# A change to a kernel

A Trainium2 kernel in Tile for eight cores. Each change is traced through the code before it is run; then its result is given, and at the end why.

## The inputs

From the reference program:

~~~python
D_MODEL = 1024
BATCH = 1
SEQ = 256
DEPTH = 2
PLE_DIM = 256
D_FF = 2816
D_RNN = D_MODEL
RNN_BLOCKS = 16
RNN_BW = D_RNN // RNN_BLOCKS
CONV_W = 4
RG_C = 8.0
N_HEADS = 8
HEAD_DIM = 128
D_ATTN = N_HEADS * HEAD_DIM
Q_BLOCK = 128
N_IN = 2 * D_RNN + 3 * D_ATTN + N_HEADS + 2 * D_MODEL
EPS = 1e-6
kernel_name = "hybrid_rglru_fox_macaron_ple"
_drawn_inputs = setup_float32
def setup_float32(seed: int = 0) -> dict:
    key = jax.random.key(0)
    ks = jax.random.split(key, 32)
    f32 = jnp.float32
    def nrm(k, shape, fan_in):
        return jax.random.normal(k, shape, f32) * (fan_in ** -0.5)
    def gain(k, shape):
        return 1.0 + 0.05 * jax.random.normal(k, shape, f32)
    def small(k, shape):
        return 0.02 * jax.random.normal(k, shape, f32)
    a_c = jax.random.uniform(ks[12], (DEPTH, D_RNN), f32, 0.9, 0.999)
    s = a_c ** (1.0 / RG_C)
    rg_lambda = jnp.log(s) - jnp.log1p(-s)
    return {
        "x": jax.random.normal(ks[0], (BATCH, SEQ, D_MODEL), f32),
        "p": jax.random.normal(ks[1], (DEPTH, BATCH, SEQ, PLE_DIM), f32),
        "ffn1_norm": gain(ks[2], (DEPTH, D_MODEL)),
        "ffn1_w_in": nrm(ks[3], (DEPTH, D_MODEL, 2 * D_FF), D_MODEL),
        "ffn1_w_out": nrm(ks[4], (DEPTH, D_FF, D_MODEL), D_FF),
        "mix_norm": gain(ks[5], (DEPTH, D_MODEL)),
        "w_in": nrm(ks[6], (DEPTH, D_MODEL, N_IN), D_MODEL),
        "merge_b": small(ks[7], (DEPTH, 2 * D_MODEL)),
        "conv_w": nrm(ks[8], (DEPTH, CONV_W, D_RNN), CONV_W),
        "conv_b": small(ks[9], (DEPTH, D_RNN)),
        "rg_wa": nrm(ks[10], (DEPTH, RNN_BLOCKS, RNN_BW, RNN_BW), RNN_BW),
        "rg_ba": small(ks[11], (DEPTH, D_RNN)),
        "rg_wx": nrm(ks[13], (DEPTH, RNN_BLOCKS, RNN_BW, RNN_BW), RNN_BW),
        "rg_bx": small(ks[14], (DEPTH, D_RNN)),
        "rg_lambda": rg_lambda,
        "f_b": jax.random.uniform(ks[15], (DEPTH, N_HEADS), f32, 1.0, 4.0),
        "q_norm": gain(ks[16], (DEPTH, HEAD_DIM)),
        "k_norm": gain(ks[17], (DEPTH, HEAD_DIM)),
        "w_rnn_out": nrm(ks[18], (DEPTH, D_RNN, D_MODEL), D_RNN),
        "w_attn_out": nrm(ks[19], (DEPTH, D_ATTN, D_MODEL), D_ATTN),
        "w_o": nrm(ks[20], (DEPTH, D_MODEL, D_MODEL), D_MODEL),
        "ffn2_norm": gain(ks[21], (DEPTH, D_MODEL)),
        "ffn2_w_in": nrm(ks[22], (DEPTH, D_MODEL, 2 * D_FF), D_MODEL),
        "ffn2_w_out": nrm(ks[23], (DEPTH, D_FF, D_MODEL), D_FF),
        "ple_norm": gain(ks[24], (DEPTH, D_MODEL)),
        "ple_w_gate": nrm(ks[25], (DEPTH, D_MODEL, D_MODEL), D_MODEL),
        "ple_b_gate": small(ks[26], (DEPTH, D_MODEL)),
        "ple_w_proj": nrm(ks[27], (DEPTH, PLE_DIM, D_MODEL), PLE_DIM),
        "final_norm": gain(ks[28], (D_MODEL,)),
    }
def setup_float32(seed=0):
    import zlib
    import numpy as np
    out = dict(_drawn_inputs(seed))
    spreads = {}
    factors = {'merge_b': 8.0,
     'rg_ba': 24.377,
     'rg_bx': 8.0,
     'q_norm': 6.325,
     'k_norm': 7.063,
     'ple_norm': 5.034,
     'ple_b_gate': 8.0}
    for name, (base, spread) in spreads.items():
        noise = np.random.default_rng([zlib.crc32(name.encode()), seed]).standard_normal(out[name].shape)
        drawn = base * np.exp(spread * noise) if base else spread * noise
        out[name] = __import__('jax').numpy.asarray(drawn.astype(out[name].dtype))
    for name, factor in factors.items():
        out[name] = (out[name] * factor).astype(out[name].dtype)
    return out
def setup_inputs():
    return {k: jnp.asarray(v).astype(jnp.bfloat16) for k, v in setup_float32(0).items()}
~~~

## The kernel

This version passes the check below. Parts that the changes do not touch are left out, as marked.

~~~python
from contextlib import nullcontext
from concourse import mybir
import concourse.bass as bass
from concourse import masks
BF = mybir.dt.bfloat16
HF = mybir.dt.float16
F32 = mybir.dt.float32
ACTF = mybir.ActivationFunctionType
ALU = mybir.AluOpType
AX = mybir.AxisListType
SH = ("core_a", "core_b", "hbm")
# ... lines 12 to 22 stand in the diff
        "ple_w_gate": (None, None, SH),
        "ple_w_proj": (None, None, SH),
        "conv_w": (None, None, SH),
        "conv_b": last,
        "rg_ba": last,
        "rg_bx": last,
        "rg_lambda": last,
        "rg_wa": (None, SH, None, None),
        "rg_wx": (None, SH, None, None),
# ... lines 32 to 34 left out
def kernel(tc, ins, outs):
    nc = tc.nc
    V, S, PE, G = nc.vector, nc.scalar, nc.tensor, nc.gpsimd
# ... lines 38 to 40 left out
    with (
        tc.sbuf_pool(name="const", bufs=1) as cp,
        tc.sbuf_pool(name="wts", bufs=1) as wp,
        tc.sbuf_pool(name="work", bufs=2) as wk,
        tc.sbuf_pool(name="xch", bufs=2) as xp,
        tc.sbuf_pool(name="xch1", bufs=1) as xq,
        tc.psum_pool(name="big", bufs=4) as pbig,
        tc.psum_pool(name="sm", bufs=3) as psm,
        tc.psum_pool(name="idle", bufs=1) as pidle,
    ):
# ... lines 51 to 53 left out
        def ld(dst, src):
            i = nc.sync.dma_start(out=dst, in_=src)
            if len(loads) >= window[0]:
                tc.add_manual_dep(
                    i.ins, loads[-window[0]].ins.name,
                    mybir.DependencyInfo(mybir.DependencyClass.Sync, mybir.DependencyReason.DATA),
                    reason="pace loads")
            loads.append(i)
        identf = cp.tile([128, 128], F32, name="identf")
        masks.make_identity(nc, identf[:])
        ident = cp.tile([128, 128], BF, name="ident")
        V.tensor_copy(ident[:], identf[:])
        maskf = cp.tile([128, 128], F32, name="maskf")
        masks.make_causal_mask(nc, maskf[:], mask_val=-1e30)
        cmask = cp.tile([128, 128], BF, name="cmask")
        V.tensor_copy(cmask[:], maskf[:])
        negUf = cp.tile([128, 128], F32, name="negUf")
        masks.make_upper_triangular(nc, negUf[:], val=-1.0)
        negU = cp.tile([128, 128], HF, name="negU")
        V.tensor_copy(negU[:], negUf[:])
        posL = cp.tile([128, 128], HF, name="posL")
        V.tensor_scalar(posL[:], negUf[:], 1.0, None, op0=ALU.add)
        gfill = cp.tile([128, 512], BF, name="gfill")
# ... lines 77 to 82 stand in the diff
        xown = cp.tile([128, 2, 128], BF, name="xown")
        gx0 = cp.tile([128, 8], BF, name="gx0")
        qk2 = cp.tile([128, 2, 2, 128], BF, name="qk2")
        fb = cp.tile([128, 2], BF, name="fb")
        R_F1, R_MX, R_F2, R_PL, R_CB, R_BA, R_BX, R_LM, R_PB, R_MA, R_MB, R_CW, R_FN = 0, 2, 4, 6, 8, 10, 12, 14, 16, 18, 20, 22, 30
# ... lines 88 to 94 stand in the diff
                    ld(tin[l][:, :, s * 352:s * 352 + 256], srcs[s][:, :, 0:256])
                    if s == 0:
                        ld(xtok[:, 1, :], ins["x"][0, T:2 * T, :])
                for s in range(2):
                    ld(tin[l][:, :, s * 352 + 256:(s + 1) * 352], srcs[s][:, :, 256:352])
            else:
# ... lines 101 to 111 stand in the diff
                src = ins["w_in"][l, :, bass.ds(pid * n + c, n)].rearrange("(p a) n -> p a n", a=8)
                for q in range(0, 8, NJ[l]):
                    ld(win[l][:, q:q + NJ[l], o:o + n], src[:, q:q + NJ[l], :])
                if o == 256:
                    with nc.allow_non_contiguous_dma("forget gate column"):
                        ld(win[l][:, :, 384:385], ins["w_in"][l, :, bass.ds(pid + 5120, 1)].rearrange("(p a) n -> p a n", a=8))
            for lst, n in ((rgA, "rg_wa"), (rgX, "rg_wx")):
                t = wp.tile([128, 128], BF, name=f"{n}{l}")
                V.memset(t[:], 0.0)
                for b in range(2):
                    small(t[b * 64:(b + 1) * 64, b * 64:(b + 1) * 64], ins[n][l, b])
                lst[l] = t
            for lst, n in ((wr, "w_rnn_out"), (wa, "w_attn_out"), (wo, "w_o")):
                t = wp.tile([128, 8, 128], BF, name=f"{n}{l}")
                ld(t[:], ins[n][l].rearrange("(p a) n -> p a n", a=8))
                lst[l] = t
        def load_ple(l):
            pg[l] = wp.tile([128, 8, 128], BF, name=f"pg{l}")
            ld(pg[l][:], ins["ple_w_gate"][l].rearrange("(p a) n -> p a n", a=8))
            pp[l] = wp.tile([128, 2, 128], BF, name=f"ppw{l}")
            small(pp[l][:], ins["ple_w_proj"][l].rearrange("(p a) n -> p a n", a=2))
        S.dma_start(out=gx0[:], in_=ins["ffn1_norm"][0:1, :].rearrange("o (p j) -> (o p) j", j=8))
        ld(xtok[:, 0, :], ins["x"][0, 0:T, :])
        for r, n in ((R_CB, "conv_b"), (R_BA, "rg_ba"), (R_BX, "rg_bx"), (R_LM, "rg_lambda"), (R_PB, "ple_b_gate")):
            G.dma_start(out=prow[r:r + 2, :], in_=ins[n][:, :])
        G.dma_start(out=prow[R_CW:R_CW + 8, :], in_=ins["conv_w"].rearrange("l k c -> (l k) c"))
        window[0] = 4
        load_ffn(0, "ffn1", f1in, f1out, first=True)
        window[0] = 3
        small(xown[:], ins["x"][0, :, bass.ds(pid * 128, 128)].rearrange("(h p) c -> p h c", p=128))
        for r, n, o in ((R_F1, "ffn1_norm", 0), (R_MX, "mix_norm", 0), (R_F2, "ffn2_norm", 0), (R_PL, "ple_norm", 0), (R_MA, "merge_b", 0), (R_MB, "merge_b", 1024), (R_FN, "final_norm", 0)):
            if r == R_FN:
                small(prow[r:r + 1, :], ins[n][bass.ds(pid * 128, 128)].unsqueeze(0))
            else:
                small(prow[r:r + 2, :], ins[n][:, bass.ds(pid * 128 + o, 128)])
        for i, n in enumerate(("q_norm", "k_norm")):
            small(qk2[:, :, i, :], ins[n][:, :].unsqueeze(0).to_broadcast([128, 2, 128]))
# ... lines 149 to 157 stand in the diff
        load_mix(1)
        load_ffn(1, "ffn2", f2in, f2out)
        load_ple(1)
        identh = cp.tile([128, 128], HF, name="identh")
        V.tensor_copy(identh[:], identf[:])
        ones8 = cp.tile([8, 128], F32, name="ones8")
        V.memset(ones8[:], 1.0)
        onesc = cp.tile([128, 1], BF, name="onesc")
        V.memset(onesc[:], 1.0)
        par = cp.tile([128, 40], F32, name="par")
        npar = cp.tile([128, 40], F32, name="npar")
        sp = cp.tile([128, 2], F32, name="sp")
        sn = cp.tile([128, 2], F32, name="sn")
        c8 = cp.tile([128, 2], F32, name="c8")
        c16 = cp.tile([128, 2], F32, name="c16")
        cdiag = cp.tile([128, 8, 128], BF, name="cdiag")
        sel = cp.tile([128, 6, T], BF, name="sel")
        V.tensor_copy(sel[:], ident[:, R_CB:R_CB + 6].unsqueeze(2).to_broadcast([128, 6, T]))
        hpar = cp.tile([128, 40], F32, name="hpar")
        gq = cp.tile([128, 2, 128], F32, name="gq")
        fbf = cp.tile([128, 2], F32, name="fbf")
# ... lines 179 to 181 left out
        def params():
            pps = psm.tile([128, 128], BF, tag="sm", name="pps")
            PE.transpose(pps[:], prow[:], ident[:])
            V.tensor_copy(par[:], pps[:, 0:40])
            V.tensor_scalar(npar[:], par[:], -1.0, None, op0=ALU.mult)
# ... lines 187 to 200 left out
        def xfer(dst, src, stream, **pat):
            with tc.collective(replica_groups=GROUPS, shared_outs=[dst], sems=1, stream=stream) as cc:
                (recv,) = cc.sems
                with tc.issue_after(sent[-1]) if sent else nullcontext():
                    inc = cc.remote_dma_broadcast_einops(dst, src, remote_sem=recv, **pat)
                trig = [i for i in nc.cur_bb.bb.instructions if type(i).__name__ == "InstRemoteDMABroadcastHostgenTriggerAnt"]
                sent.append(trig[-1])
                cc.wait_inc(recv, inc, acquire=[dst])
        def gather(src, dst, kind, h):
            xfer(dst, src, (kind, h), repeat="R (q j) f -> S (R q) j f", sizes={"q": 16, "j": 8})
        def bc(rb, n):
            return rb[:].unsqueeze(1).to_broadcast([128, n, T])
# ... lines 213 to 219 left out
        def upd(s, d, half):
            g = GAINS[s.nupd]
            s.nupd += 1
            if g is not None:
# ... lines 224 to 229 left out
                if not last:
                    s.xg = xp.tile([128, 8, T], HF, tag=f"xg{s.h}", name="xg")
# ... lines 232 to 240 left out
        def ST(s, l, f):
            ps = psm.tile([1, T], F32, tag="sm", name="ps_st")
# ... lines 243 to 247 left out
            s.st = xp.tile([8, T], F32, tag=f"st8{s.h}", name="st8")
            xfer(s.st[:], row[:], ("s", s.h), repeat="R p f -> S (R p) f")
            yield
        def PRE(s, l, f):
# ... lines 252 to 258 left out
        def RB(s, l, f):
            ps = psm.tile([128, T], F32, tag="sm", name="ps_rb")
            PE.matmul(ps[:], lhsT=ones8[:], rhs=s.st[:], start=True, stop=True)
            yield
            s.rb = wk.tile([128, T], F32, tag=f"rb{s.h}", name="rb")
# ... lines 264 to 267 left out
        def RC(s, l, f):
            ps = psm.tile([128, 1], F32, tag="sm", name="ps_rc")
# ... lines 270 to 276 left out
        def X0(s, l, f):
            h = s.h
            s.xg = xp.tile([128, 8, T], HF, tag=f"xg{h}", name="xg")
            xv = xtok[:, h, :].rearrange("t (p j) -> t j p", j=8)
            pss = []
            for q in range(2):
                ps = pbig.tile([128, 4, T], BF, tag="big", name="ps_xt")
                for j in range(4):
                    PE.transpose(ps[:, j, :], xv[:, 4 * q + j, :], ident[:])
                pss.append(ps)
                yield
            for q in range(2):
                V.tensor_tensor(s.xg[:, 4 * q:4 * q + 4, :], pss[q][:], gx0[:, 4 * q:4 * q + 4].unsqueeze(2).to_broadcast([128, 4, T]), op=ALU.mult)
                yield
        def XR(s, l, f):
            h = s.h
            junk = wk.tile([128, 1024], BF, tag="fout", name="junkx")
            ssx = wk.tile([128, 1], F32, tag="ssx", name="ssx")
            S.activation(junk[:], xtok[:, h, :], ACTF.Square, accum_out=ssx[:])
            yield
            ps = psm.tile([128, T], F32, tag="sm", name="ps_rb0")
            PE.matmul(ps[:], lhsT=ssx[:].to_broadcast([128, 128]), rhs=identf[:], start=True, stop=True)
            yield
            s.rb = wk.tile([128, T], F32, tag=f"rb{h}", name="rb")
            S.activation(s.rb[:], ps[:], ACTF.Ln, scale=1.0 / 1024, bias=epsc[:])
            yield
            S.activation(s.rb[:], s.rb[:], ACTF.Exp, scale=-0.5)
            yield
        def XO(s, l, f):
            pxo = psm.tile([128, T], BF, tag="sm", name="ps_xo")
            PE.transpose(pxo[:], xown[:, s.h, :], ident[:])
            yield
# ... lines 309 to 388 stand in the diff
            pass
        def mix_begin(l):
            m = Mix()
            m.rxp = cp.tile([128, 3 + 256], HF, name=f"rxp{l}")
            G.memset(m.rxp[:, 0:3], 0.0)
            m.kT = cp.tile([128, 256], HF, name=f"kT{l}")
            m.v = cp.tile([128, 2, 128], HF, name=f"v{l}")
            m.lf = cp.tile([128, 2, 2], HF, name=f"lf{l}")
            m.hh = cp.tile([128, 256], F32, name=f"hh{l}")
            return m
        mixes = [mix_begin(l) for l in range(2)]
        def Q(s, l, f):
            s.pa = pbig.tile([128, 385], F32, tag="big", name="ps_qkv")
            for j in range(8):
                PE.matmul(s.pa[:], lhsT=s.xg[:, j, :], rhs=win[l][:, j, 0:385], start=(j == 0), stop=(j == 7))
                if j in (3, 7):
                    yield
        def pair(s, l, off):
            p = pbig.tile([128, 2, T], F32, tag="big", name="ps_pair")
            for i in range(2):
                for j in range(8):
                    PE.matmul(p[:, i, :], lhsT=win[l][:, j, off + 128 * i:off + 128 + 128 * i], rhs=s.xg[:, j, :], start=(j == 0), stop=(j == 7))
            return p
        def R(s, l, f):
            s.prx = pair(s, l, 385)
            yield
        def M(s, l, f):
            s.pab = pair(s, l, 641)
            yield
        def N(s, l, f):
# ... lines 419 to 436 left out
        def F(s, l, f):
# ... lines 438 to 454 left out
        def VC(s, l, f):
            S.activation(mixes[l].v[:, s.h, :], s.pa[:, 256:384], ACTF.Copy, scale=s.rc[:])
            yield
        def C(s, l, f):
            m, h = mixes[l], s.h
            V.tensor_tensor(m.rxp[:, 3 + h * T:3 + (h + 1) * T], s.prx[:, 0, :], s.rb[:], op=ALU.mult)
            yield
            pc_ = psm.tile([128, T], F32, tag="sm", name="ps_cv")
            PE.matmul(pc_[:], lhsT=prow[:], rhs=sel[:, l, :], start=True, stop=False)
            for k in range(4):
                PE.matmul(pc_[:], lhsT=cdiag[:, 4 * l + k, :], rhs=m.rxp[:, h * T + k:h * T + k + T], start=False, stop=(k == 3))
            yield
            s.xc = wk.tile([128, T], HF, tag="xc", name="xc")
            V.tensor_copy(s.xc[:], pc_[:])
            yield
        def GE(s, l, f):
            s.g = wk.tile([128, T], F32, tag="g", name="g")
            V.tensor_tensor(s.g[:], s.prx[:, 1, :], s.rb[:], op=ALU.mult)
            yield
            g2 = wk.tile([128, T], F32, tag="g2", name="g2")
            V.tensor_tensor(g2[:], s.g[:], s.g[:], op=ALU.mult)
            yield
            V.tensor_scalar(g2[:], g2[:], 0.044715, 1.0, op0=ALU.mult, op1=ALU.add)
            yield
            V.tensor_tensor(g2[:], g2[:], s.g[:], op=ALU.mult)
# ... lines 480 to 490 stand in the diff
        def QT(s, l, f):
            s.pt = psm.tile([128, 2, 128], HF, tag="sm", name="ps_qt")
            for i in range(2):
                PE.transpose(s.pt[:, i, :], s.qk[:, i, :], identh[:])
            yield
            s.qT = wk.tile([128, 128], HF, tag="qT", name="qT")
            S.copy(s.qT[:], s.pt[:, 0, :])
            yield
        def KC(s, l, f):
            V.tensor_copy(mixes[l].kT[:, s.h * T:(s.h + 1) * T], s.pt[:, 1, :])
            yield
        def L(s, l, f):
            m, h = mixes[l], s.h
            pgx = psm.tile([128, 2, T], F32, tag="sm", name="ps_g")
            for i, (w, r) in enumerate(((rgA, R_BA), (rgX, R_BX))):
                PE.matmul(pgx[:, i, :], lhsT=prow[:], rhs=sel[:, r - R_CB + l, :], start=True, stop=False)
                PE.matmul(pgx[:, i, :], lhsT=w[l][:], rhs=s.xc[:], start=False, stop=True)
            yield
# ... lines 509 to 520 stand in the diff
            yield
            E2 = wk.tile([128, T], F32, tag="E2", name="E2")
            V.tensor_tensor(E2[:], A_[:], A_[:], op=ALU.mult)
            yield
            V.tensor_scalar(E2[:], E2[:], 1.0, -1e-18, op0=ALU.subtract, op1=ALU.min)
            yield
            S.activation(E2[:], E2[:], ACTF.Ln, scale=-1.0)
# ... lines 528 to 534 stand in the diff
            init = 0.0 if h == 0 else m.hh[:, h * T - 1:h * T]
            V.tensor_tensor_scan(m.hh[:, h * T:(h + 1) * T], A_[:], E2[:], init, op0=ALU.mult, op1=ALU.add)
            yield
        def SC(s, l, f):
            m, h = mixes[l], s.h
            nk = (h + 1) * T
            sc = psm.tile([128, nk], F32, tag="sm", name="ps_s")
            for kc in range(h + 1):
                o = sc[:, kc * T:(kc + 1) * T]
                if kc == h:
                    PE.matmul(o, lhsT=ident[:], rhs=cmask[:], start=True, stop=False)
                for i in range(2):
                    PE.matmul(o, lhsT=m.lf[:, kc, i:i + 1].to_broadcast([128, 128]), rhs=(negU if kc == h else posL)[:], start=(kc != h and i == 0), stop=False)
                PE.matmul(o, lhsT=s.qT[:], rhs=m.kT[:, kc * T:(kc + 1) * T], start=False, stop=True)
            yield
            mx = wk.tile([128, 1], F32, tag="mx", name="mx")
            V.tensor_reduce(mx[:], sc[:], axis=AX.X, op=ALU.max, negate=True)
            yield
            s.P = wk.tile([128, nk], HF, tag=f"P{h}", name="P")
            rs = wk.tile([128, 1], F32, tag="rs", name="rs")
            S.activation(s.P[:], sc[:], ACTF.Exp, bias=mx[:], accum_out=rs[:])
# ... lines 556 to 558 left out
            V.tensor_scalar(s.P[:], s.P[:], rs[:], None, op0=ALU.mult)
            yield
        def PT(s, l, f):
            h = s.h
            ptp = psm.tile([128, h + 1, 128], HF, tag="sm", name="ps_pt")
# ... lines 564 to 566 left out
            s.PT = wk.tile([128, h + 1, 128], HF, tag=f"PT{h}", name="PT")
            V.tensor_copy(s.PT[:], ptp[:])
            yield
        def AV(s, l, f):
            h = s.h
            po = psm.tile([128, T], F32, tag="sm", name="ps_av")
            for kc in range(h + 1):
                PE.matmul(po[:], lhsT=mixes[l].v[:, kc, :], rhs=s.PT[:, kc, :], start=(kc == 0), stop=(kc == h))
            yield
            s.yp1 = xp.tile([128, T], HF, tag="yp1", name="yp1")
            V.tensor_copy(s.yp1[:], po[:])
            yield
            s.yb = xq.tile([128, 8, T], HF, tag=f"yb{h}", name="yb")
            gather(s.yp1[:], s.yb[:], "yb", h)
            yield
        def YA(s, l, f):
            h = s.h
            yp0 = xp.tile([128, T], HF, tag="yp0", name="yp0")
            V.tensor_tensor(yp0[:], mixes[l].hh[:, h * T:(h + 1) * T], s.g[:], op=ALU.mult)
            yield
            s.ya = xq.tile([128, 8, T], HF, tag=f"ya{h}", name="ya")
            gather(yp0[:], s.ya[:], "ya", h)
            yield
        def MG(s, l, f):
            s.ab = ab = wk.tile([128, 2, T], F32, tag="ab", name="ab")
            V.tensor_tensor(ab[:], s.pab[:], bc(s.rb, 2), op=ALU.mult)
            yield
# ... lines 594 to 604 stand in the diff
            for i, (w, y) in enumerate(((wa[l], s.yb), (wr[l], s.ya))):
                for j in range(8):
                    PE.matmul(s.py[:, i, :], lhsT=w[:, j, :], rhs=y[:, j, :], start=(j == 0), stop=(j == 7))
                yield
        def MM(s, l, f):
            ab, mg = s.ab, xp.tile([128, T], HF, tag="mg", name="mg")
            V.tensor_tensor(ab[:, 1, :], ab[:, 1, :], s.py[:, 0, :], op=ALU.mult)
            yield
            V.tensor_tensor(ab[:, 0, :], ab[:, 0, :], s.py[:, 1, :], op=ALU.mult)
            yield
            V.tensor_tensor(mg[:], ab[:, 0, :], ab[:, 1, :], op=ALU.add)
            yield
            s.mga = xq.tile([128, 8, T], HF, tag=f"gm{s.h}", name="mga")
            gather(mg[:], s.mga[:], "mg", s.h)
            yield
        def WO(s, l, f):
            ps = psm.tile([128, T], F32, tag="sm", name="ps_wo")
            for j in range(8):
                PE.matmul(ps[:], lhsT=wo[l][:, j, :], rhs=s.mga[:, j, :], start=(j == 0), stop=(j == 7))
            yield
            yield from upd(s, ps, False)
        ppr = cp.tile([128, 2, 256], F32, name="ppr")
        def PP(s, l, f):
            pT = wk.tile([128, 2, 256], BF, tag="pT", name="pT")
            pv = ptok[:, l, :, :].rearrange("t h (p a) -> t h a p", a=2)
            ps = psm.tile([128, 2, 256], BF, tag="sm", name="ps_pT")
            for a in range(2):
                for h in range(2):
                    PE.transpose(ps[:, a, h * T:(h + 1) * T], pv[:, h, a, :], ident[:])
            yield
            V.tensor_copy(pT[:], ps[:])
            yield
            ps2 = psm.tile([128, 256], F32, tag="sm", name="ps_pp")
            for a in range(2):
                PE.matmul(ps2[:], lhsT=pp[l][:, a, :], rhs=pT[:, a, :], start=(a == 0), stop=(a == 1))
# ... lines 640 to 642 left out
        def PL(s, l, f):
            s.pl = psm.tile([128, T], F32, tag="sm", name="ps_pl")
            for j in range(8):
                PE.matmul(s.pl[:], lhsT=pg[l][:, j, :], rhs=s.xg[:, j, :], start=(j == 0), stop=(j == 7))
            yield
        def PLE(s, l, f):
            t = wk.tile([128, T], F32, tag="plt", name="plt")
            V.tensor_tensor(t[:], s.pl[:], s.rb[:], op=ALU.mult)
# ... lines 651 to 661 stand in the diff
            yield from upd(s, t, False)
        def FX(s, l, f):
            ps = psm.tile([128, 128], F32, tag="sm", name="ps_fx")
            PE.transpose(ps[:], s.xfin[:], identf[:])
            yield
            pay = xp.tile([128, 128], HF, tag="xpay", name="xpay")
            V.tensor_copy(pay[:], ps[:])
            yield
            s.yf = xp.tile([128, 8, 128], HF, tag=f"xg{s.h}", name="yfin")
            xfer(s.yf[:], pay[:], ("xg", s.h), repeat="R p f -> S p R f")
            yield
        def PA(s, l, f):
            params()
            yield
        A, B = St(), St()
# ... lines 677 to 684 stand in the diff
        def run(txt):
            for tok in txt.split():
                if tok[0] == "W":
                    warm(int(tok[1:]))
                    continue
                if tok not in live:
                    live[tok] = STEPS[tok[3:]](A if tok[0] == "A" else B, int(tok[1]), KINDS.get(tok[2], 0))
# ... lines 692 to 736 stand in the diff
        for s in (A, B):
            h = s.h
            for _ in RC(s, 1, 0):
                pass
            o = wk.tile([128, 1024], BF, tag="fout", name="fout")
            V.tensor_scalar(o[:, 0:640], s.yf[:, 0:5, :].rearrange("p r f -> p (r f)"), s.rc[:], None, op0=ALU.mult)
            nc.sync.dma_start(out=out[0, h * T:(h + 1) * T, 0:640], in_=o[:, 0:640])
            S.activation(o[:, 640:1024], s.yf[:, 5:8, :].rearrange("p r f -> p (r f)"), ACTF.Copy, scale=s.rc[:])
            nc.scalar.dma_start(out=out[0, h * T:(h + 1) * T, 640:1024], in_=o[:, 640:1024])
~~~

## The check

Each version is built for the chip and then run in the instruction-level simulator with its race detector on. The run must end, and the outputs must be finite and agree with the reference within bounds. A version can fail by a data race, a semaphore race, a deadlock, NaN or inf, wrong values, a read of memory that it has not written, or a refusal by the build. The simulator fills memory that was never written with NaN and refuses most reads of bytes that still belong to an earlier tile. Tile gives a tile its slot at its first write; tiles of one tag take their slots in the order in which the code first writes them, while other ready work may be reordered; a deadlock over slots is found when the kernel is built.

## Change 1, to the kernel above

~~~diff
--- before.py
+++ after.py
@@ -12,11 +12,12 @@
 GROUPS = [list(range(8))]
 T = 128
 EPS = 1e-6
+SC64 = 2.0 ** -64
 def input_shard_spec():
     last = (None, SH)
     return {
-        "ffn1_w_out": (None, SH, None),
-        "ffn2_w_out": (None, SH, None),
+        "ffn1_w_out": (None, None, SH),
+        "ffn2_w_out": (None, None, SH),
         "w_rnn_out": (None, None, SH),
         "w_attn_out": (None, None, SH),
         "w_o": (None, None, SH),
@@ -77,6 +78,10 @@
         V.memset(gfill[:], 0.0)
         epsc = cp.tile([128, 1], F32, name="epsc")
         V.memset(epsc[:], EPS)
+        n64 = cp.tile([128, 1], F32, name="n64")
+        V.memset(n64[:], -44.3614196)
+        sc64 = cp.tile([128, 1], F32, name="sc64")
+        V.memset(sc64[:], SC64)
         prow = cp.tile([128, 128], BF, name="prow")
         V.memset(prow[:], 0.0)
         xtok = cp.tile([128, 2, 1024], BF, name="xtok")
@@ -88,7 +93,7 @@
         f1in, f1out, f2in, f2out, win, wr, wa, wo, pg, pp, rgA, rgX = ([None, None] for _ in range(12))
         def load_ffn(l, nm, tin, tout, first=False):
             tin[l] = wp.tile([128, 8, 704], BF, name=f"{nm}in{l}")
-            tout[l] = wp.tile([128, 3, 1024], BF, name=f"{nm}out{l}")
+            tout[l] = (wp.tile([128, 8, 2, 128], BF, name=f"{nm}outa{l}"), wp.tile([96, 8, 128], BF, name=f"{nm}outb{l}"))
             srcs = [ins[nm + "_w_in"][l, :, bass.ds(pid * 352 + 2816 * s, 352)].rearrange("(p a) n -> p a n", a=8) for s in range(2)]
             if first:
                 for s in range(2):
@@ -101,11 +106,10 @@
                 for s in range(2):
                     for q in range(0, 8, NJ[l]):
                         ld(tin[l][:, q:q + NJ[l], s * 352:(s + 1) * 352], srcs[s][:, q:q + NJ[l], :])
-            V.memset(tout[l][0:32, 2, :], 0.0)
-            wsrc = ins[nm + "_w_out"][l]
+            wsrc = ins[nm + "_w_out"][l].rearrange("(r x) n -> r x n", x=352)
             for k in range(2):
-                ld(tout[l][:, k, :], wsrc[k * 128:(k + 1) * 128, :])
-            ld(tout[l][32:128, 2, :], wsrc[256:352, :])
+                ld(tout[l][0][:, 4 * k:4 * k + 4], wsrc[4 * k:4 * k + 4, 0:256, :].rearrange("r (p k) n -> p r k n", k=2))
+            ld(tout[l][1][:], wsrc[:, 256:352, :].rearrange("r p n -> p r n"))
         def load_mix(l):
             win[l] = wp.tile([128, 8, 897], BF, name=f"win{l}")
             for o, c, n in ((0, 2048, 128), (128, 3072, 128), (256, 4096, 128), (385, 0, 128), (513, 1024, 128), (641, 5128, 128), (769, 6152, 128)):
@@ -149,9 +153,9 @@
         small(fb[:], ins["f_b"].rearrange("l o -> o l").to_broadcast([128, 2]))
         load_mix(0)
         window[0] = 2
-        load_ffn(0, "ffn2", f2in, f2out)
         ptok = cp.tile([128, 2, 2, 256], BF, name="ptok")
         ld(ptok[:], ins["p"].rearrange("l o (h p) n -> p (l o) h n", p=128))
+        load_ffn(0, "ffn2", f2in, f2out)
         load_ple(0)
         window[0] = 3
         load_ffn(1, "ffn1", f1in, f1out)
@@ -309,80 +313,72 @@
             s.xn = wk.tile([128, T], F32, tag=f"xn{s.h}", name=f"xn{s.h}")
             V.tensor_copy(s.xn[:], pxo[:])
             yield
-        def gu(s, wi, n, offs):
-            p = pbig.tile([128, 2 * n, T], F32, tag="big", name="ps_gu")
-            setattr(s, f"p{n}", p)
-            for i, o in enumerate(offs):
+        CH = ((0, 256, 2, 128), (1, 256, 2, 128), (256, 352, 1, 96))
+        def gu(s, wi, i, ks):
+            for k in ks:
+                a, b, st, m = CH[k]
                 for j in range(8):
-                    PE.matmul(p[:, i, :], lhsT=wi[:, j, o:o + 128], rhs=s.xg[:, j, :], start=(j == 0), stop=(j == 7))
-                if i % 2 == 1:
-                    yield
+                    PE.matmul(s.gu[i][0:m, k, :], lhsT=wi[:, j, 352 * i + a:352 * i + b:st], rhs=s.xg[:, j, :], start=(j == 0), stop=(j == 7))
         def G2(s, l, f):
-            s.a = wk.tile([128, 3, T], HF, tag="act", name="act")
-            yield from gu(s, (f1in, f2in)[f][l], 2, (0, 128, 352, 480))
+            s.gu = []
+            for i in range(2):
+                s.gu.append(pbig.tile([128, 3, T], F32, tag="big", name="ps_gu"))
+                gu(s, (f1in, f2in)[f][l], i, (0, 1))
+                yield
         def G1(s, l, f):
-            yield from gu(s, (f1in, f2in)[f][l], 1, (224, 576))
-        def xact(s, n, k0):
-            p = getattr(s, f"p{n}")
-            t = wk.tile([128, n, T], HF, tag=f"t{n}", name="t")
+            for i in range(2):
+                gu(s, (f1in, f2in)[f][l], i, (2,))
+                yield
+        def xact(s, n, k0, m):
+            p = s.gu[0][0:m, k0:k0 + n, :]
+            t = wk.tile([m, n, T], HF, tag=f"t{n}", name="t")
             setattr(s, f"t{n}", t)
-            V.tensor_tensor(t[:], p[:, 0:n, :], bc(s.rb, n), op=ALU.mult)
-            yield
-            e = wk.tile([128, n, T], F32, tag=f"e{n}", name="e")
+            V.tensor_tensor(t[:], p, s.rb[0:m, :].unsqueeze(1).to_broadcast([m, n, T]), op=ALU.mult)
+            yield
+            e = wk.tile([m, n, T], F32, tag=f"e{n}", name="e")
             S.activation(e[:], t[:], ACTF.Exp, scale=-1.0)
             yield
-            V.tensor_scalar(e[:], e[:], 1e18, 1.0, op0=ALU.min, op1=ALU.add)
-            yield
-            S.activation(e[:], e[:], ACTF.Ln)
-            yield
-            r = wk.tile([128, n, T], HF, tag=f"r{n}", name="r")
-            S.activation(r[:], e[:], ACTF.Exp, scale=-1.0)
-            yield
-            V.tensor_tensor(s.a[:, k0:k0 + n, :], getattr(s, f"u{n}")[:], r[:], op=ALU.mult)
-            yield
-        def uact(s, n):
-            u = wk.tile([128, n, T], HF, tag=f"u{n}", name="u")
+            S.activation(e[:], e[:], ACTF.Ln, scale=SC64, bias=sc64[0:m, :])
+            yield
+            r = wk.tile([m, n, T], HF, tag=f"r{n}", name="r")
+            S.activation(r[:], e[:], ACTF.Exp, scale=-1.0, bias=n64[0:m, :])
+            yield
+            a = xp.tile([m, n, T], HF, tag=f"act{n}", name="act")
+            setattr(s, f"a{n}", a)
+            V.tensor_tensor(a[:], getattr(s, f"u{n}")[:], r[:], op=ALU.mult)
+            yield
+        def uact(s, n, k0, m):
+            u = wk.tile([m, n, T], HF, tag=f"u{n}", name="u")
             setattr(s, f"u{n}", u)
-            V.tensor_tensor(u[:], getattr(s, f"p{n}")[:, n:2 * n, :], bc(s.rb, n), op=ALU.mult)
+            V.tensor_tensor(u[:], s.gu[1][0:m, k0:k0 + n, :], s.rb[0:m, :].unsqueeze(1).to_broadcast([m, n, T]), op=ALU.mult)
             yield
             V.tensor_tensor(u[:], u[:], getattr(s, f"t{n}")[:], op=ALU.mult)
             yield
         def X2(s, l, f):
-            yield from xact(s, 2, 0)
+            yield from xact(s, 2, 0, 128)
         def X1(s, l, f):
-            yield from xact(s, 1, 2)
+            yield from xact(s, 1, 2, 96)
         def U2(s, l, f):
-            yield from uact(s, 2)
+            yield from uact(s, 2, 0, 128)
         def U1(s, l, f):
-            yield from uact(s, 1)
-        def O(s, l, f):
-            w = (f1out, f2out)[f][l]
-            s.po = []
-            for i in range(2):
-                po = pbig.tile([128, 4, T], F32, tag="big", name="ps_o")
-                s.po.append(po)
-                for k in range(3):
-                    for n in range(4):
-                        PE.matmul(po[:, n, :], lhsT=w[:, k, (4 * i + n) * 128:(4 * i + n + 1) * 128], rhs=s.a[:, k, :], start=(k == 0 and n == 0), stop=(k == 2 and n == 3))
-                yield
-        def CPa(s, l, f):
-            s.fpay = xp.tile([128, 8, T], HF, tag="fpay", name="fpay")
-            S.copy(s.fpay[:, 0:4, :], s.po[0][:])
-            yield
-        def CPb(s, l, f):
-            V.tensor_copy(s.fpay[:, 4:6, :], s.po[1][:, 0:2, :])
-            yield
-        def CPc(s, l, f):
-            S.copy(s.fpay[:, 6:8, :], s.po[1][:, 2:4, :])
-            yield
-        def XF(s, l, f):
-            s.got = xq.tile([128, 8, T], HF, tag=f"gm{s.h}", name="fgot")
-            xfer(s.got[:], s.fpay[:], ("got", s.h), rearrange="R p S f -> S p R f")
+            yield from uact(s, 1, 2, 96)
+        def H2(s, l, f):
+            s.ha = xq.tile([128, 8, 2 * T], HF, tag=f"ha{s.h}", name="ha")
+            xfer(s.ha[:], s.a2[:].rearrange("p k f -> p (k f)"), ("ha", s.h), repeat="R p f -> S p R f")
+            yield
+        def H1(s, l, f):
+            s.hb = xq.tile([96, 8, T], HF, tag=f"hb{s.h}", name="hb")
+            xfer(s.hb[:], s.a1[:, 0, :], ("hb", s.h), repeat="R p f -> S p R f")
             yield
         def SUM(s, l, f):
+            wa_, wb_ = (f1out, f2out)[f][l]
             ps = psm.tile([128, T], F32, tag="sm", name="ps_sum")
-            for j in range(8):
-                PE.matmul(ps[:], lhsT=identh[:], rhs=s.got[:, j, :], start=(j == 0), stop=(j == 7))
+            for r in range(8):
+                for k in range(2):
+                    PE.matmul(ps[:], lhsT=wa_[:, r, k, :], rhs=s.ha[:, r, k * T:(k + 1) * T], start=(r == 0 and k == 0), stop=False)
+            yield
+            for r in range(8):
+                PE.matmul(ps[:], lhsT=wb_[:, r, :], rhs=s.hb[:, r, :], start=False, stop=(r == 7))
             yield
             yield from upd(s, ps, True)
         class Mix:
@@ -480,11 +476,9 @@
             yield
             S.activation(g2[:], g2[:], ACTF.Exp, scale=-1.5957691216057308)
             yield
-            V.tensor_scalar(g2[:], g2[:], 1e18, 1.0, op0=ALU.min, op1=ALU.add)
-            yield
-            S.activation(g2[:], g2[:], ACTF.Ln)
-            yield
-            S.activation(g2[:], g2[:], ACTF.Exp, scale=-1.0)
+            S.activation(g2[:], g2[:], ACTF.Ln, scale=SC64, bias=sc64[:])
+            yield
+            S.activation(g2[:], g2[:], ACTF.Exp, scale=-1.0, bias=n64[:])
             yield
             V.tensor_tensor(s.g[:], s.g[:], g2[:], op=ALU.mult)
             yield
@@ -509,12 +503,10 @@
             e = wk.tile([128, 2, T], F32, tag="eri", name="eri")
             S.activation(e[:], pgx[:], ACTF.Exp, scale=-1.0)
             yield
-            V.tensor_scalar(e[:], e[:], 1e18, 1.0, op0=ALU.min, op1=ALU.add)
-            yield
-            S.activation(e[:], e[:], ACTF.Ln)
+            S.activation(e[:], e[:], ACTF.Ln, scale=SC64, bias=sc64[:])
             yield
             r = wk.tile([128, T], F32, tag="ri", name="ri")
-            S.activation(r[:], e[:, 0, :], ACTF.Exp, scale=-1.0)
+            S.activation(r[:], e[:, 0, :], ACTF.Exp, scale=-1.0, bias=n64[:])
             yield
             A_ = wk.tile([128, T], F32, tag="A", name="A")
             S.activation(A_[:], r[:], ACTF.Exp, scale=c8[:, l:l + 1])
@@ -528,7 +520,7 @@
             yield
             V.scalar_tensor_tensor(E2[:], E2[:], 0.5, e[:, 1, :], op0=ALU.mult, op1=ALU.subtract)
             yield
-            S.activation(E2[:], E2[:], ACTF.Exp)
+            S.activation(E2[:], E2[:], ACTF.Exp, bias=n64[:])
             yield
             V.tensor_tensor(E2[:], E2[:], s.xc[:], op=ALU.mult)
             yield
@@ -594,11 +586,9 @@
             for i, r in enumerate((R_MA, R_MB)):
                 S.activation(ab[:, i, :], ab[:, i, :], ACTF.Exp, scale=-1.0, bias=pc(r, l, True))
                 yield
-            V.tensor_scalar(ab[:], ab[:], 1e18, 1.0, op0=ALU.min, op1=ALU.add)
-            yield
-            S.activation(ab[:], ab[:], ACTF.Ln)
-            yield
-            S.activation(ab[:], ab[:], ACTF.Exp, scale=-1.0)
+            S.activation(ab[:], ab[:], ACTF.Ln, scale=SC64, bias=sc64[:])
+            yield
+            S.activation(ab[:], ab[:], ACTF.Exp, scale=-1.0, bias=n64[:])
             yield
         def Y(s, l, f):
             s.py = pbig.tile([128, 2, T], F32, tag="big", name="ps_y")
@@ -651,11 +641,9 @@
             yield
             S.activation(t[:], t[:], ACTF.Exp, scale=-1.0, bias=pc(R_PB, l, True))
             yield
-            V.tensor_scalar(t[:], t[:], 1e18, 1.0, op0=ALU.min, op1=ALU.add)
-            yield
-            S.activation(t[:], t[:], ACTF.Ln)
-            yield
-            S.activation(t[:], t[:], ACTF.Exp, scale=-1.0)
+            S.activation(t[:], t[:], ACTF.Ln, scale=SC64, bias=sc64[:])
+            yield
+            S.activation(t[:], t[:], ACTF.Exp, scale=-1.0, bias=n64[:])
             yield
             V.tensor_tensor(t[:], t[:], ppr[:, l, s.h * T:(s.h + 1) * T], op=ALU.mult)
             yield
@@ -677,8 +665,7 @@
         A.h, B.h = 0, 1
         for s in (A, B):
             s.npre = s.nupd = 0
-        STEPS = dict(ST=ST, PRE=PRE, RB=RB, RC=RC, X0=X0, XR=XR, XO=XO, G2=G2, G1=G1, X2=X2, X1=X1, U2=U2, U1=U1, O=O, CPa=CPa, CPb=CPb,
-                     CPc=CPc, XF=XF, SUM=SUM, Q=Q, R=R, M=M, N=N, F=F, VC=VC, C=C, GE=GE, QT=QT, KC=KC, L=L, SC=SC, PT=PT, AV=AV, YA=YA,
+        STEPS = dict(ST=ST, PRE=PRE, RB=RB, RC=RC, X0=X0, XR=XR, XO=XO, G2=G2, G1=G1, X2=X2, X1=X1, U2=U2, U1=U1, H2=H2, H1=H1, SUM=SUM, Q=Q, R=R, M=M, N=N, F=F, VC=VC, C=C, GE=GE, QT=QT, KC=KC, L=L, SC=SC, PT=PT, AV=AV, YA=YA,
                      MG=MG, Y=Y, MM=MM, WO=WO, PP=PP, PL=PL, PLE=PLE, FX=FX, PA=PA)
         KINDS = dict(a=0, b=1)
         live = {}
@@ -692,45 +679,42 @@
                 next(live[tok])
         ET = mybir.EngineType
         PLAN = (
-            "A0aXR W5 A0aX0 A0aX0 A0aX0 A0aXR A0aX0 A0aXR A0aG2 A0aXR B0aXR A0aG2 B0aX0 A0aU2 B0aX0 A0aX2 B0aX0 B0aXR A0aX2 B0aX0 "
-            "A0aG1 B0aXR B0aXR A0aU2 A0aX2 B0aG2 A0aX2 A0aU1 A0aX1 A0aX2 A0aU1 A0aX1 A0aX2 B0aG2 A0aX1 A0aX1 A0aX1 A0aX1 B0aG1 "
-            "B0aU2 B0aX2 A0aO B0aU2 B0aX2 B0aX1 B0aX2 B0aX1 B0aU1 A0aO B0aX2 B0aX1 A0aCPa B0aU1 B0aX1 A0aCPb A0aXO B0aX2 B0aXO "
-            "B0aX1 A0aXO B0aX2 A0aCPc B0aX1 A0iPA A0aXF W1 B0aO B0aO B0aCPa B0aXO A0iPRE B0iPRE B0aCPc B0aCPb A0aSUM B0aXF A0aSUM "
-            "A0aSUM A0aSUM A0aSUM A0aPRE W2 A0aST A0aST A0aST B0aSUM B0aSUM A0mQ B0aSUM B0aSUM B0aSUM B0aPRE A0mRC A0mRB A0mRC A0mQ "
-            "A0mRC A0mRB A0mRB B0aST A0mF A0mR A0mVC A0mF B0aST A0mF B0aST A0mN B0mQ A0mF A0mF A0mN A0mF A0mC A0mF A0mN A0mGE B0mQ "
-            "A0mN A0mGE A0mN A0mGE A0mN B0mRC B0mRB A0mGE A0mN B0mRC B0mR A0mGE B0mRC B0mRB B0mF B0mN A0mGE B0mF B0mRB A0mQT B0mN "
-            "A0mC B0mC A0mQT A0mKC B0mN B0mC B0mGE A0mC B0mF A0mSC B0mN B0mF B0mGE A0mL B0mN A0mGE B0mC B0mVC A0mSC A0mGE B0mM A0mL "
-            "B0mN A0mSC B0mF A0mL B0mN A0mL A0mSC B0mL B0mF A0mSC B0mQT A0mL B0mF A0mGE A0mM B0mL B0mKC A0mL B0mGE B0mL B0mQT A0mL "
-            "B0mL A0mPT B0mGE A0mL B0mSC A0mPT B0mL A0mL A0mMG B0mL A0mAV A0mL B0mSC B0mGE A0mL A0mAV A0mMG A0mL B0mSC B0mL A0mAV "
-            "A0mL A0mMG B0mL B0mSC A0mYA B0mL B0mSC A0mYA B0mL W5 B0mPT B0mGE B0mL A0mMG B0mPT B0mGE B0mL A0mMG B0mAV B0mGE B0mMG "
-            "A0mY B0mAV A0mMG B0mL B0mAV B0mMG B0mGE B0mMG A0mMM A0mY B0mYA B0mMG B0mYA B0mMG A0mMM B0mMG A0mMM A0mMM W2 B0mY B0mMM "
-            "B0mY A0pPP B0mMM B0mMM A0mWO A0pPP B0mMM A0pPP A0mWO A0pPP A0mWO A0mWO A0mWO A0mPRE W2 A0mST A0mST B0mWO A0mST A0bG1 "
-            "B0mWO B0mWO B0mWO B0mPRE B0mWO A0bRB B0mST A0bRB A0bG2 B0mST A0bRB B0mST A0bX1 A0bG2 A0bU1 A0bX1 A0bU1 A0bX1 A0bX1 "
-            "B0bRB A0bX1 A0bX2 B0bG2 B0bRB A0bX1 A0bU2 A0bX2 B0bRB A0bX2 A0bU2 B0bG2 A0bX2 A0bX2 A0bX2 B0bG1 B0bX2 B0bU2 B0bX2 "
-            "B0bX2 A0bO B0bU1 B0bX1 B0bX2 B0bU2 B0bU1 B0bX1 A0bO B0bX2 B0bX1 B0bX1 B0bX2 A0bCPa A0bCPb A0bCPc B0bX1 A0bXF B0bX1 W3 "
-            "B0bO B0bO B0bCPa B0bCPb A0bSUM B0bCPc B0bXF A0bSUM A0bSUM A0bSUM A0bSUM A0bPRE W2 A0bST A0bST A0bST W1 B0bSUM A0pPL "
-            "B0bSUM B0bSUM B0bSUM A0pRB B0bPRE B0bSUM B0bST A0pRB A0pRB B0bST A0pPLE B0bST A0pPLE A0pPLE W3 B0pPL A0pPLE A0pPLE "
-            "A0pPLE B0pRB A0pPLE B0pRB A0pPLE A0pPLE A0pPLE A0pPRE B0pRB W1 A0pST B0pPLE A0pST B0pPLE A0pST B0pPLE B0pPLE B0pPLE W3 "
-            "A1aG2 B0pPLE B0pPLE B0pPLE B0pPLE B0pPLE A1aRB B0pPRE A1aG2 A1aRB A1aRB B0pST A1aX2 A1aG1 B0pST A1aU2 A1aX2 B0pST "
-            "A1aX2 B1aG2 A1aU2 A1aX2 A1aU1 A1aX1 A1aX2 A1aU1 A1aX1 A1aX2 B1aRB A1aX1 B1aG2 A1aX1 B1aRB A1aX1 B1aRB A1aX1 B1aG1 "
-            "B1aX2 B1aU2 B1aX2 A1aO B1aX2 B1aX1 B1aX2 B1aU1 B1aX1 B1aU2 A1aO B1aX2 B1aU1 B1aX1 B1aX1 B1aX2 A1aCPa A1aCPb B1aX1 "
-            "A1aCPc B1aX1 W2 B1aO A1aXF B1aO B1aCPa A1aSUM B1aCPc B1aCPb B1aXF A1aSUM A1aSUM A1aSUM A1aSUM A1aPRE W2 A1aST A1aST "
-            "A1aST B1aSUM A1pPP A1mQ B1aSUM A1pPP B1aSUM B1aSUM A1mRB B1aSUM B1aPRE A1mQ A1mRB A1mRB B1aST A1mR B1aST B1aST A1mRC "
-            "B1mQ A1mC A1mRC A1mGE A1mRC A1mF A1mN B1mRC A1mGE A1mF A1mC A1mVC A1mGE B1mRC B1mQ A1mF A1mN A1mGE A1mC B1mRC A1mF "
-            "A1mN A1mF B1mR A1mGE A1mF B1mN B1mF A1mF B1mF A1mN A1mGE B1mN A1mN A1mN B1mRB B1mF B1mN A1mL A1mN B1mF B1mN B1mRB B1mM "
-            "B1mN A1mL B1mF B1mN B1mRB A1mL A1mGE B1mC A1mL A1mQT B1mN B1mC B1mF B1mGE A1mGE A1mKC A1mQT A1mL B1mQT B1mF A1mSC B1mC "
-            "B1mVC B1mKC B1mL A1mL B1mGE A1mSC B1mQT A1mM A1mL A1mSC B1mGE A1mL B1mL A1mGE A1mSC A1mL B1mGE A1mSC B1mSC B1mL B1mGE "
-            "A1mL B1mL A1mMG A1mPT A1pPP A1mL B1mL B1mSC A1mL A1mMG B1mL A1mPT A1mL W1 A1mAV B1mSC A1mAV A1mYA A1mMG A1mAV B1mL "
-            "A1mYA B1mGE B1mL B1mSC B1mGE A1mMG B1mL B1mSC B1mGE B1mL A1mMG W3 B1mPT B1mGE B1mL B1mPT A1mMG B1mMG B1mAV B1mL A1mY "
-            "B1mAV B1mMG B1mL B1mAV A1mY B1mMG A1mMM B1mYA B1mMG B1mYA A1mMM B1mMG A1pPP B1mMG A1mMM A1mMM W2 B1mY B1mMM B1mY B1mMM "
-            "A1mWO B1mMM B1mMM A1mWO A1mWO A1mWO A1mWO A1mPRE W2 A1mST A1mST A1mST B1mWO A1bG2 B1mWO B1mWO B1mWO B1mPRE B1mWO B1mST "
-            "A1bG2 B1mST B1mST A1bRB B1bG2 A1bRB A1bRB A1bX2 B1bRB A1bG1 A1bU2 A1bX2 B1bRB A1bX2 B1bRB A1bU2 A1bX2 B1bG2 A1bX1 "
-            "A1bX2 A1bU1 A1bX1 A1bX2 A1bX1 B1bG1 A1bU1 A1bX1 B1bU2 A1bX1 B1bX2 A1bX1 B1bU2 B1bX2 A1bO B1bX1 B1bU1 B1bX1 B1bX2 B1bX1 "
-            "A1bO B1bU1 B1bX2 B1bX1 B1bX2 B1bX1 B1bX2 A1bCPa B1bX1 A1bCPb B1bO A1bCPc A1bXF B1bO B1bCPa B1bCPb B1bCPc A1bSUM B1bXF "
-            "A1bSUM A1bSUM A1bSUM A1bPRE A1bSUM W2 A1bST B1bSUM A1bST A1bST B1bSUM B1bSUM B1bSUM A1pPL B1bSUM B1bPRE A1pRB B1bST "
-            "A1pRB B1bST A1pRB B1bST A1pPLE W1 B1pPL A1pPLE A1pPLE B1pRB A1pPLE A1pPLE B1pRB A1pPLE A1pPLE B1pRB B1pPLE A1pPLE W2 "
-            "A1pFX B1pPLE A1pPLE A1pFX B1pPLE A1pST A1pFX B1pPLE A1pST B1pPLE A1pST B1pPLE B1pPLE W3 B1pFX B1pPLE B1pPLE B1pFX "
-            "B1pST B1pFX B1pST B1pST "
+            "W5 A0aX0 A0aXR A0aX0 A0aX0 A0aXR A0aX0 A0aXR A0aXR A0aG2 B0aXR B0aX0 A0aX2 B0aX0 B0aX0 A0aX2 B0aXR A0aX2 B0aX0 A0aG2 "
+            "B0aXR A0aX2 B0aXR B0aG2 A0aU2 A0aU2 A0aG1 A0aX2 A0aH2 B0aX2 A0aG1 A0aX1 B0aX2 A0aX1 B0aG2 B0aX2 A0aU1 A0aX1 A0aU1 "
+            "B0aX2 A0aX1 B0aG1 B0aU2 A0aX1 B0aG1 B0aU2 A0aH1 B0aX1 B0aX2 B0aU1 B0aX1 B0aH2 B0aU1 B0aX1 B0aX1 B0aX1 W3 A0aSUM B0aH1 "
+            "A0iPA A0aSUM A0aXO B0aXO A0aXO B0aXO A0iPRE B0aSUM B0iPRE A0aSUM A0aSUM A0aSUM A0aSUM B0aSUM A0aPRE A0aST B0aSUM A0aST "
+            "A0aST B0aSUM B0aSUM B0aSUM B0aPRE W2 B0aST A0mR B0aST B0aST A0mRC A0mQ A0mRC A0mRC B0mRC A0mQ B0mRC B0mRC B0mQ A0mF "
+            "A0mN A0mF A0mVC A0mF A0mRB A0mN B0mQ A0mF A0mF A0mRB A0mF A0mN A0mF A0mRB B0mR A0mN A0mC B0mN A0mN B0mF A0mN B0mVC "
+            "B0mN A0mGE A0mC A0mN B0mN B0mRB B0mF A0mGE B0mN A0mC A0mQT B0mF B0mN A0mL B0mRB A0mGE B0mN B0mM A0mQT B0mRB A0mGE A0mL "
+            "B0mN B0mC B0mF A0mL B0mF A0mKC B0mC B0mF A0mGE B0mGE A0mL B0mF A0mSC A0mGE B0mMG A0mL B0mC B0mQT A0mSC A0mGE A0mM A0mL "
+            "B0mQT A0mSC B0mKC A0mL A0mGE B0mMG A0mSC A0mL B0mL B0mGE A0mSC B0mMG A0mL B0mSC B0mL B0mGE A0mMG A0mL A0mPT B0mL B0mSC "
+            "A0mL B0mMG B0mL A0mPT A0mL W1 A0mAV B0mSC A0mAV B0mL B0mSC A0mAV A0mYA B0mMG B0mL B0mSC A0mYA A0mMG B0mL W2 B0mPT "
+            "B0mGE B0mL B0mPT B0mGE B0mL A0mMG B0mAV B0mL B0mGE B0mAV B0mL B0mAV A0mMG W1 A0mY B0mL B0mGE A0mMG B0mGE A0mY B0mYA "
+            "A0mMM B0mYA A0mMM A0mMM W1 B0mY A0mMM B0mMM B0mY B0mMM B0mMM A0mWO B0mMM A0mWO A0mWO A0mWO W1 A0pPP A0mWO A0mPRE A0mST "
+            "A0pPP A0mST A0pPP A0mST A0pPP B0mWO A0bG2 B0mWO B0mWO B0mWO B0mPRE B0mWO A0bRB B0mST A0bRB A0bG2 B0mST A0bRB B0mST "
+            "A0bX2 A0bG1 A0bX2 A0bU2 A0bG1 A0bX2 A0bU2 A0bX1 A0bX2 B0bRB A0bU1 B0bG2 A0bX1 A0bX2 B0bRB A0bU1 A0bH2 A0bX1 B0bRB "
+            "A0bX1 B0bG2 B0bX2 A0bX1 B0bX2 A0bH1 B0bG1 B0bX2 B0bU2 B0bG1 B0bX2 B0bU2 B0bX1 B0bX2 B0bX1 A0bSUM B0bU1 B0bH2 B0bX1 "
+            "B0bU1 B0bX1 B0bX1 B0bH1 A0bSUM A0bSUM A0bSUM A0bSUM A0bSUM A0bPRE W2 A0bST B0bSUM A0bST A0bST B0bSUM A0pPL B0bSUM "
+            "A0pRB B0bSUM B0bSUM B0bSUM B0bPRE A0pRB B0bST A0pRB B0bST A0pPLE B0bST A0pPLE A0pPLE W3 B0pPL A0pPLE A0pPLE B0pRB "
+            "A0pPLE A0pPLE A0pPLE B0pRB A0pPRE A0pPLE B0pRB W1 A0pST B0pPLE A0pST B0pPLE A0pST B0pPLE B0pPLE B0pPLE W3 A1aG2 B0pPLE "
+            "B0pPLE B0pPLE A1aRB B0pPLE B0pPRE B0pST A1aRB A1aG2 B0pST A1aRB B0pST A1aX2 A1aG1 A1aX2 A1aU2 B1aG2 A1aX2 A1aX1 A1aU2 "
+            "A1aX2 A1aX1 B1aRB A1aX2 A1aX1 A1aH2 A1aG1 B1aRB B1aG2 A1aX1 B1aRB A1aU1 B1aX2 A1aU1 B1aX2 B1aG1 A1aX1 B1aU2 B1aX2 "
+            "A1aH1 B1aG1 B1aU2 B1aX2 B1aX1 A1aSUM B1aX2 B1aX1 B1aU1 B1aH2 B1aX1 B1aU1 B1aX1 A1aSUM B1aX1 B1aH1 A1aSUM A1aSUM A1aSUM "
+            "A1aSUM A1aPRE W2 A1aST B1aSUM A1aST A1aST B1aSUM A1mRB A1mQ B1aSUM A1mRB B1aSUM B1aSUM A1mRB B1aPRE A1mQ B1aSUM A1mRC "
+            "B1aST A1mRC A1mR B1aST A1mRC A1mN B1aST A1mF A1mF A1mVC B1mR A1mN A1mGE A1mF A1mC A1mN A1mGE A1mF A1mN B1mRC A1mF A1mN "
+            "B1mQ A1mGE A1mN B1mRC B1mRC A1mF A1mN B1mRB A1mGE B1mQ A1mF A1mGE B1mRB A1mGE B1mRB A1mQT A1mGE B1mN B1mF A1mC A1mKC "
+            "B1mF B1mC A1mQT A1mM B1mN A1mC B1mF A1mGE B1mN B1mGE B1mF A1mL B1mN B1mF B1mVC B1mN A1mSC B1mF B1mN A1mL B1mC A1mSC "
+            "A1mL B1mN B1mM A1mSC B1mF B1mC A1mL A1mMG A1mL A1mSC B1mQT B1mGE A1mSC B1mL A1mMG A1mL A1mPT B1mKC B1mQT A1mL B1mL "
+            "A1mPT B1mSC A1mL B1mGE B1mL B1mMG A1mAV A1mL A1pPP A1mMG B1mSC A1mL B1mL A1mAV A1mL B1mSC A1mAV B1mGE A1mL B1mL B1mSC "
+            "A1mMG A1mYA B1mL B1mGE A1mYA B1mSC A1mMG B1mL W5 B1mPT B1mGE A1pPP B1mL B1mPT A1mY B1mMG B1mL B1mGE B1mL B1mAV B1mMG "
+            "B1mGE A1pPP B1mL A1mY B1mMG B1mAV B1mL B1mAV B1mMG A1mMM B1mYA A1mMM B1mYA A1pPP A1mMM A1mMM W3 B1mY B1mMM B1mY A1mWO "
+            "B1mMM B1mMM A1mWO B1mMM A1mWO A1mWO A1mWO A1mPRE W2 A1mST A1mST A1mST B1mWO B1mWO A1bG2 B1mWO B1mWO B1mWO B1mPRE B1mST "
+            "A1bRB B1mST A1bG2 B1mST A1bRB A1bRB A1bX2 A1bG1 A1bU2 A1bX2 A1bG1 A1bX2 A1bU2 A1bX1 B1bRB A1bX2 B1bG2 A1bU1 B1bRB "
+            "A1bX2 A1bX1 A1bU1 A1bH2 B1bRB A1bX1 B1bG2 B1bX2 A1bX1 A1bX1 B1bX2 A1bH1 B1bX2 B1bG1 B1bU2 B1bX2 B1bG1 B1bX1 B1bU2 "
+            "B1bX1 A1bSUM B1bX2 B1bX1 B1bU1 B1bH2 B1bX1 B1bU1 B1bX1 A1bSUM B1bH1 A1bSUM A1bSUM A1bSUM A1bPRE A1bSUM W2 A1bST B1bSUM "
+            "A1bST A1bST B1bSUM A1pPL B1bSUM A1pRB B1bSUM B1bSUM B1bPRE B1bSUM B1bST A1pRB B1bST A1pRB B1bST A1pPLE A1pPLE W2 B1pPL "
+            "A1pPLE B1pRB A1pPLE B1pRB A1pPLE A1pPLE B1pRB W1 A1pFX B1pPLE A1pPLE B1pPLE A1pFX A1pPLE A1pFX B1pPLE W1 A1pST B1pPLE "
+            "A1pST B1pPLE A1pST B1pPLE W2 B1pFX B1pPLE B1pPLE B1pFX B1pST B1pFX B1pST B1pST "
         )
         with tc.manual_schedule(engines={ET.PE, ET.Activation, ET.DVE}):
             run(PLAN)
~~~

### Trace

1. Hunks in order.
 - `SC64 = 2.0 ** -64`; both `w_out` shards move from rows to the last axis.
 - `n64` and `sc64`, each [128,1] F32, are new in `cp`.
 - `tout[l]` becomes a pair, [128,8,2,128] and [96,8,128], with new loads; the zero fill goes.
 - The `ptok` load moves ahead of `load_ffn(0, "ffn2", ...)`.
 - `gu`, `G2`, `G1`, `xact`, `uact` now use PSUM tiles [128,3,T] (tag "big") and tags `act2`, `act1` in `xp`. `O`, `CPa`, `CPb`, `CPc`, `XF` and tag `fpay` go. `H2`, `H1` broadcast into `ha{h}`, `hb{h}` in `xq`. `SUM` becomes the output matmul.
 - `GE`, `L`, `MG`, `PLE` drop the clamp-and-add.
 - `STEPS` and `PLAN` follow.

2. Does the new sharding compute the same product? Before, a core multiplied its 352 rows into all 1024 columns and exchanged partial sums. Now it holds [2816,128] per layer, and `"(r x) n -> r x n", x=352` gives [8,352,128], so r is the source core. `srcs` takes columns `pid * 352`, so core r owns hidden units 352r to 352r+351. `SUM` over all r yields 128 own columns, the shape `upd` received before.

3. Do the hidden units line up inside a core? `CH[0]` with i=0 reads columns 0,2,...,254 (128), `CH[1]` reads 1,3,...,255 (128), `CH[2]` reads 256 to 351 (96). With i=1 they start at 352, 353 and 608; the last column is 703 of 704. PSUM partition p of chunk k is unit 2p+k. The weight load uses `"r (p k) n -> p r k n", k=2`, which also puts unit 2p+k at [p,r,k]. For p=0, k=1 both give unit 1; for p=127, k=1 both give 255. Chunk 2 maps unit 256+p to partition p in `tout[l][1]`.

4. Is every weight byte written? The loop's k=0 writes r 0 to 3 and k=1 writes r 4 to 7 of `tout[l][0]`; the last `ld` writes all of the 96-partition tile. The old zero fill covered rows that no longer exist, and no matmul reads partitions 96 to 127 of chunk 2: `s.gu[i][0:m, k, :]`, `t`, `u`, `e`, `r`, `a1` and `hb` all use m=96.

5. PSUM accumulation. A `ps_gu` tile is 3*128*4 = 1536 bytes, inside a 2 KiB bank. Chunk 0 runs eight matmuls, closes, then chunk 1 starts. The Trainium skill's PSUM page says a starting matmul clears the written bits of the whole bank on its quadrants, not the data; since chunk 0 is complete, its sums stay. Chunk 2 in `G1` starts after both. In `SUM` only r=0,k=0 starts, and sixteen plus eight matmuls accumulate without another start there.

6. Can `G1`'s write collide with `X2` or `U2` reading the same bank? They are the same tile, and Tile serializes two engines on one bank of one tensor. For A0a the order is X2 reading `gu[0]`, U2 reading `gu[1]`, then both G1s. For A1a the first G1 falls between X2 steps, but the first X2 has already read the bank. No cycle forms.

7. Slots of tag "big" are four. A's X0 takes two, A's G2 two and B's X0 two, and two of these six reuse A's freed X0 slots, because A's four X0 tokens come before B's first. B's G2 tiles take the slots that B's own X0 frees at its last two steps. `ps_qkv` and `ps_pair` follow after U1 has read `gu[1]`. Tag "sm" has three: `ps_sum` stays open across `PA` and the two `XO` transposes, whose copies precede B's `SUM`. No slot deadlock appears.

8. Sigmoid arithmetic. Ln receives 2^-64*e + 2^-64 = (1+e)*2^-64, giving ln(1+e) - 44.3614. Exp with scale -1 and bias -44.3614 gives 1/(1+e). In `L`, `E2` is 0.5*ln(1-A²) - e1, so the offset is +44.36, and `bias=n64[:]` cancels it. Can e overflow without the `min`? FFN and mixer gates have deviation near 1; `ple_norm` scaled by 5.034 gives gates in the twenties, far below 88. The Ln argument stays positive and finite. Single-precision spacing at 44 is about 4e-6, harmless. `sc64` and `n64` are memset before any use.

9. Generator counts, since an extra `next` would stop the build. `L` has twelve yields, and A0mL occurs twelve times. `MG` has five and A0mMG occurs five times. `X2` has five and A0aX2 occurs five times, with both A0aU2 before the fifth, so `u2` exists. A0aSUM rises from five to six, matching the one added yield. The fourth A0aXR, which writes `rb`, precedes the first A0aX2.

10. Exchange. `H2` sends [128,256] into [128,8,256] by `"R p f -> S p R f"`, the form `FX` uses; `H1` sends [96,128] into [96,8,128]. Reuse of `ha{h}`: a core sends the next A broadcast only after `WO`, which needs every core's `mg`, and that follows each core's `SUM` by data. `cc.wait_inc(recv, inc, acquire=[dst])` orders the read after arrival. `act` in `xp` has two buffers.

11. Space. The `w_out` tiles stay at 6144 bytes. `fpay` frees 4096; `ha` adds 8192 and `hb` 4096, a net 8192. Visible tiles sum to wts 116768, const about 25000, work 32448, `xch` 13824, `xch1` 24576: about 212600, against the skill's approximate 208 KiB (212992). Tiles in the left-out lines (`s.qk`, `row`) come on top, so the approximate figure would be passed by a little or more. Their sizes, and the exact scratch carved out, are not printed, so a refusal is possible but not proved.

12. Weighing. Mapping, accumulation, token counts, slots and arithmetic all close on printed lines. The riskiest new access is the read of `ha` and `hb` in `SUM`, closed by `cc.wait_inc`. The main remaining doubt is the 8 KiB growth, which would be met first, at build, if the limit is as tight as the approximate figure. The rest fits together closely enough that a pass is the likelier forecast.

Verdict before the run: it passes the check (chance of passing: 66 in 100).

### Result

The version was refused by the build.

~~~text
ValueError: Not enough space for pool "xch1" with 24 kb per partition, max_allocated=0 in MemoryType.SB. There was 17.84375 kb per partition left
Pool allocated at kernel.py:53
~~~

## Trying a fix

Step 11 counts this shortage. Pool "xch1" wants 24 kb: `ha` and `hb` take 12, `yb`, `ya` and `gm` 12; 17.84375 kb is left. At least 6.16 kb must go. `ha` and `hb` are dead once `SUM` ends, so they can share the slots of `ya` and `gm`, saving 8 kb.

~~~diff
--- before.py
+++ after.py
@@ -364,9 +364,9 @@
             yield from uact(s, 1, 2, 96)
         def H2(s, l, f):
-            s.ha = xq.tile([128, 8, 2 * T], HF, tag=f"ha{s.h}", name="ha")
+            s.ha = xq.tile([128, 8, 2 * T], HF, tag=f"ya{s.h}", name="ha")
             xfer(s.ha[:], s.a2[:].rearrange("p k f -> p (k f)"), ("ha", s.h), repeat="R p f -> S p R f")
             yield
         def H1(s, l, f):
-            s.hb = xq.tile([96, 8, T], HF, tag=f"hb{s.h}", name="hb")
+            s.hb = xq.tile([96, 8, T], HF, tag=f"gm{s.h}", name="hb")
             xfer(s.hb[:], s.a1[:, 0, :], ("hb", s.h), repeat="R p f -> S p R f")
             yield
~~~

Pool "xch1" falls to 16 kb: `ya` 8, `yb` 4, `gm` 4, with 1.84 kb spare. The new risk is a remote write into a shared slot still being read. A core sends `ya` only after `xg`, which needs every peer's `SUM`; it sends the next `ha` and `hb` only after an `xg` that needs every peer's `WO`, hence its `Y`. Those orders hold by data. A hidden fault in the long `PLAN` or in untested numerics remains the main doubt. Chance of passing: 80 in 100.

The patched version passed the check.

The run confirms that 16 kb fits and that both slot reuses pass the detector; the patched version was not run on a chip. It cures the fault for the check, gives up only separate slots, and neither changed line was tested alone, though either alone leaves a pool of 20 kb, above the 17.84375 kb left. "Step 11 counts this shortage" claims too much: it held a refusal "possible but not proved". That `xg` follows `SUM` and `WO` rests partly on left-out lines.

## Why change 1 failed

In this kernel, without `offset=`, each tag of a pool with `bufs=1` holds its own slot, as large as its largest tile, on every partition, whether or not the tiles live at the same time. The message gives the deciding rule, that the pool must fit what is left. Before the change six tags took 12288 bytes. The change doubled that, while dropping `fpay` gave 4096 back in pool `xch`.

On a chip. The build refuses this version, so no program exists and nothing reaches a chip.

The trace in hindsight. Step 11 came close to the fault and step 12 threw it away. Step 11's `xch1` = 24576 is right, and so are its work and `xch` sums. Its wts sum leaves out padding: each `win` tile is 14352 bytes, 14368 when padded to 32, so wts is 116800. Summing const in bytes, padded to 32, gives 25024 for its "about 25000", so the visible total is 116800 + 25024 + 32448 + 13824 + 24576 = 212672, just below the approximate 208 KiB.

"a refusal is possible but not proved" overlooked a printed shape. `QT` transposes `s.qk[:, i, :]` for two i with `identh` into an HF tile, so `s.qk` is 128 by 2 by 128 HF, at least 512 bytes. Unless its unprinted tag is one already counted, that passes the SBUF page's approximate 208 KiB. Step 11 itself said the figure "would be passed by a little or more"; step 12 still ranked a pass higher, without any ground for slack in the limit.

The message leaves 18272 bytes where the visible sum without `xch1`, 188096, and a limit of 212992 would leave 24896, so a further 6624 bytes lie in unprinted tiles or in the limit. Step 10 says that the next broadcast into `ha` comes only after `WO`. That holds between the two FFNs of a layer; from the second FFN of layer 0 to the first of layer 1 no `WO` stands between, so step 10's reason does not cover that reuse. The trace named no second fault, and the patched version showed none.

To carry over. When a change adds tiles under new tags, or enlarges the largest tile of a tag, in a nearly full SBUF, sum every pool in padded bytes, include tiles whose shape shows only in their use, and forecast a refusal once the sum passes the documented size.
